# Gated linear recurrence block with RMS norms, Strassen products and output gate

A Trainium2 kernel in Tile, and a series of changes to it. Each change is traced through the code, then its result is given.

The kernel builds a list of units (a set of matmuls with load, add and split stages a fixed number of units ahead) and of hooks between them, then runs the list once in order. The large products (`w_in`, `w_out`, `w_gate`) are done as seven Strassen products `m1` to `m7`, with each fp32 operand split into a high and a low part on ScalarE and VectorE and summed in PSUM by `mm3`. Interleaved with the x products and the early y products, 8 channel blocks per half of the sequence run a convolution, two gates and a scan with tiles of the "chain" pool, which `swap` later closes to open the "sums" pool. Intermediate results go to DRAM by `put`, whose store on the Pool queue is issued some units later, and come back by loads on the SP queue; both queues keep the code's order. Semaphores follow from the recorded reads and writes of each tile.

## The inputs

The reference program's inputs, by name, type and shape:

~~~text
x: float32 [1, 1024, 2048]
p: float32 [1, 1, 1024, 256]
rel_bias: float32 [32, 16]
norm_pre: float32 [1, 2048]
norm_post: float32 [1, 2048]
ple_w_proj: float32 [1, 256, 2048]
ple_w_gate: float32 [1, 2048, 2048]
a_w_in: float32 [1, 2048, 4096]
a_conv_w: float32 [1, 4, 2048]
a_conv_b: float32 [1, 2048]
a_w_r: float32 [1, 8, 256, 256]
a_b_r: float32 [1, 8, 256]
a_w_i: float32 [1, 8, 256, 256]
a_b_i: float32 [1, 8, 256]
a_lam: float32 [1, 2048]
a_w_out: float32 [1, 2048, 2048]
b_w_in: float32 [0, 2048, 10240]
b_w_out: float32 [0, 1024, 2048]
c_w_in: float32 [0, 2048, 7216]
c_cmp_pos_k: float32 [0, 32, 128]
c_cmp_w1_k: float32 [0, 4096, 512]
c_cmp_w2_k: float32 [0, 512, 128]
c_cmp_pos_v: float32 [0, 32, 128]
c_cmp_w1_v: float32 [0, 4096, 512]
c_cmp_w2_v: float32 [0, 512, 128]
c_w_out: float32 [0, 2048, 2048]
~~~

## The kernel

This version passes the check below.

~~~python
from contextlib import ExitStack
import concourse.bass as bass
import concourse.tile as tile
from concourse import mybir
from concourse._compat import with_exitstack
from concourse.masks import make_identity
F32 = mybir.dt.float32
F32R = mybir.dt.float32r
AF = mybir.ActivationFunctionType
ALU = mybir.AluOpType
P = 128
D = 2048
S = 1024
T = 512
NH = S // T
NK = D // P
NB = 8
KH = NK // 2
PLE = 256
ACTS = 24
EARLY = 4
EPS = 1e-6
C_G1, C_G2, C_CB, C_BR, C_BI, C_LAM, C_CW = 0, 16, 32, 48, 64, 80, 96
OPERANDS = ("b11", "b21", "t2", "t3", "t4", "t1", "b22")
@with_exitstack
def trunk_kernel(ctx, tc, xT, pT, par, w_in, w_ri, w_out, w_gate, w_ple, out):
    nc = tc.nc
    const = ctx.enter_context(tc.tile_pool(name="const", bufs=1))
    acts = ctx.enter_context(tc.tile_pool(name="acts", bufs=ACTS))
    wp = ctx.enter_context(tc.tile_pool(name="wp", bufs=3))
    vecs = ctx.enter_context(tc.tile_pool(name="vecs", bufs=7))
    pairs = ctx.enter_context(tc.tile_pool(name="pairs", bufs=13))
    smalls = ctx.enter_context(tc.tile_pool(name="smalls", bufs=1))
    dram = ctx.enter_context(tc.tile_pool(name="dram", bufs=1, space=bass.MemoryType.DRAM))
    psum = ctx.enter_context(tc.tile_pool(name="psum", bufs=8, space=bass.MemoryType.PSUM))
    ctx.enter_context(tc.manual_schedule(engines={mybir.EngineType.SP, mybir.EngineType.Pool}))
    pools = {}
    def bank(name):
        return psum.tile([P, T], F32, tag="ps", name=name)
    def act(name, dtype=F32R, shape=(P, 2, T)):
        return acts.tile(list(shape), dtype, tag="a", name=name)
    def chain_tile(tag, name, shape=(P, 2, T), dtype=F32, bufs=1):
        return pools["a"].tile(list(shape), dtype, tag=tag, name=name, bufs=bufs)
    def pair(name):
        return pairs.tile([P, 2, T], F32, tag="t", name=name)
    def one(name):
        return vecs.tile([P, T], F32, tag="v", name=name)
    def small(tag, name):
        return smalls.tile([P, 4], F32, tag=tag, name=name)
    def spill(name, shape=(P, T)):
        return dram.tile(list(shape), F32, tag=name, name=name)
    cst = const.tile([P, 160], F32, name="cst")
    def col(base, i):
        return cst[:, base + i : base + i + 1]
    ident = const.tile([P, P], F32, name="ident")
    make_identity(nc, ident)
    ones = const.tile([P, 1], F32, name="ones")
    nc.vector.memset(ones, 1.0)
    xcar = const.tile([P, NK, 3], F32, name="xcar")
    hcar = const.tile([P, NK], F32, name="hcar")
    dk = const.tile([P, 2, NK], F32, name="dk")
    def softplus_consts():
        lam = cst[:, C_LAM : C_LAM + NK]
        t = [const.tile([P, NK], F32, name=f"sp{i}") for i in range(5)]
        nc.scalar.activation(t[0], lam, AF.Abs)
        nc.scalar.activation(t[1], t[0], AF.Sigmoid, scale=-1.0)
        nc.vector.tensor_scalar(t[2], t[1], -1.0, 2.0, ALU.mult, ALU.add)
        nc.vector.reciprocal(t[2], t[2])
        nc.vector.tensor_tensor(t[0], t[1], t[2], ALU.mult)
        nc.vector.tensor_tensor(t[1], t[0], t[0], ALU.mult)
        nc.vector.tensor_scalar(t[2], t[1], 1.0 / 17, 1.0 / 15, ALU.mult, ALU.add)
        for n in (13, 11, 9, 7, 5, 3, 1):
            nc.vector.tensor_tensor(t[2], t[2], t[1], ALU.mult)
            nc.vector.tensor_scalar(t[2], t[2], 1.0, 1.0 / n, ALU.mult, ALU.add)
        nc.vector.tensor_tensor(t[2], t[2], t[0], ALU.mult)
        nc.vector.tensor_scalar(t[3], lam, -1.0, 0.0, ALU.mult, ALU.max)
        nc.vector.scalar_tensor_tensor(t[4], t[2], 2.0, t[3], op0=ALU.mult, op1=ALU.add)
        nc.vector.tensor_scalar(dk[:, 0, :], t[4], 8.0, None, ALU.mult)
        nc.vector.tensor_scalar(dk[:, 1, :], t[4], -2.0, None, ALU.mult)
    def split(hi, lo, src):
        nc.scalar.activation(hi, src, AF.Copy)
        nc.vector.tensor_tensor(lo, src, hi.bitcast(F32), ALU.subtract)
    def raw_tile(name):
        return pairs.tile([P, 1024], F32, tag="t", name=name)
    def w_tiles(name, n=1024):
        return [wp.tile([P, 1024], F32R, tag=t, name=f"{t}{name}")[:, 0:n] for t in ("whi", "wlo")]
    def mm3(ps, whi, wlo, ahi, alo, start, stop, more=False):
        nc.tensor.matmul(ps, whi, ahi, start=start, stop=False, skip_group_check=more)
        nc.tensor.matmul(ps, whi, alo, start=False, stop=False, skip_group_check=more)
        nc.tensor.matmul(ps, wlo, ahi, start=False, stop=stop, skip_group_check=more)
    def rstd_a(acc, tag):
        ps = bank(f"ss_{tag}")
        for c in range(4):
            nc.tensor.matmul(ps[:, c : c + 1], acc[:, c * P : (c + 1) * P], ones, start=True, stop=True)
        v, s, r, t = (small(f"n{i}", f"n{i}_{tag}") for i in range(4))
        nc.vector.tensor_scalar(v, ps[:, 0:4], 1.0 / D, EPS, ALU.mult, ALU.add)
        nc.scalar.activation(s, v, AF.Sqrt)
        nc.vector.reciprocal(r, s)
        nc.vector.tensor_tensor(t, r, r, ALU.mult)
        nc.vector.tensor_tensor(t, t, v, ALU.mult)
        nc.vector.tensor_scalar(t, t, -0.5, 1.5, ALU.mult, ALU.add)
        nc.vector.tensor_tensor(r, r, t, ALU.mult)
        return r
    def rstd_b(r, h, tag):
        ps = bank(f"rb_{tag}")
        for c in range(4):
            nc.tensor.matmul(ps[:, c * P : (c + 1) * P], r[:, c : c + 1].to_broadcast([P, P]), ident,
                             start=True, stop=True)
        rb = one(f"rstd_{tag}")
        nc.vector.tensor_copy(rb, ps)
        return rb
    def square(src, first, h, tag):
        if first:
            st["acc", h] = one(f"acc_{tag}")
            nc.scalar.activation(st["acc", h], src, AF.Square)
        else:
            sq = one(f"sq_{tag}")
            nc.scalar.activation(sq, src, AF.Square)
            nc.vector.tensor_tensor(st["acc", h], st["acc", h], sq, ALU.add)
    steps = []
    st = {}
    def unit(mm, stages):
        steps.append({"mm": mm, "stages": stages})
    PRE, LOAD, ADD, PART = range(4)
    def do(f):
        steps.append({"do": f})
    def plain(src, name, mm, n=1024):
        u = {}
        def load():
            u["raw"] = raw_tile(f"raw_{name}")[:, 0:n]
            nc.sync.dma_start(u["raw"], src)
        def part():
            hi, lo = w_tiles(f"_{name}", n)
            split(hi, lo, u.pop("raw"))
            u["w"] = hi, lo
        unit(lambda: mm(u), [(4, LOAD, load), (3, PART, part)])
        return u
    late = {}
    now, n_spills = [0], [0]
    def later(k, f):
        late.setdefault(now[0] + k, []).append(f)
    def put(key, d, src, k=1):
        n_spills[0] += 1
        name = f"sp{n_spills[0]}"
        def store():
            t = spill(name, src.shape)
            nc.gpsimd.dma_start(t, src)
            d[key] = t
        later(k, store)
    ops = {}
    XSEQ = [k for j in range(2) for k in range(j, NK, 2)]
    def x0(k):
        return st["x0"][k // 2][:, k % 2]
    def x_split(k):
        x = x0(k)
        a = act(f"x_{k}")
        nc.scalar.activation(a[:, 0], x, AF.Copy, scale=col(C_G1, k))
        nc.vector.scalar_tensor_tensor(a[:, 1], x, col(C_G1, k), a[:, 0].bitcast(F32), op0=ALU.mult, op1=ALU.subtract)
        ops["x", ("b11", "b21")[k % 2], k // 2] = a
    def more_x(q):
        for k in XSEQ[4 * q : 4 * q + 4]:
            nc.sync.dma_start(x0(k), xT[0, :, k, :])
    def first_loads(us):
        st["x0"] = [act(f"x0_{i}", F32) for i in range(KH)]
        raws = [raw_tile(f"raw0_{i}")[:, 0:512] for i in range(EARLY)]
        for i, k in enumerate(XSEQ[0:4]):
            nc.sync.dma_start(x0(k), xT[0, :, k, :])
            if i < 2:
                c = slice(i * 256, (i + 1) * 256)
                nc.sync.dma_start(raws[0][:, c], w_in[0, 0, 0][:, c])
            if i == 0:
                nc.sync.dma_start(cst, par)
        for p in range(1, EARLY):
            nc.sync.dma_start(raws[p], w_in[p, 0, 0][:, 0:512])
            us[p]["raw"] = raws[p]
        hi, lo = w_tiles("_first", 512)
        for i, k in enumerate(XSEQ[0:4]):
            x_split(k)
            if i < 2:
                c = slice(i * 256, (i + 1) * 256)
                split(hi[:, c], lo[:, c], raws[0][:, c])
        us[0]["w"] = hi, lo
    def warm_up():
        zero = const.tile([P, T], mybir.dt.bfloat16, name="zero")
        nc.vector.memset(zero, 0.0)
        b = bank("warm")
        for _ in range(9):
            nc.tensor.matmul(b, zero[:, 0:P], zero, start=True, stop=True)
    def second_sum(i):
        xs = pair(f"x1_{i}")
        nc.sync.dma_start(xs, xT[1, :, 2 * i : 2 * i + 2, :])
        def use():
            for j in range(2):
                square(xs[:, j], i + j == 0, 1, f"x1_{2 * i + j}")
        return use
    xd, hs, gs = {}, {}, {}
    def xbp_tile(h, n):
        return chain_tile("xb", f"xbp{h}_{n}", (P, 2, T + 4), bufs=2)
    def block_load(n):
        st["xbp", 0, n] = xbp_tile(0, n)
        for s in range(2):
            nc.sync.dma_start(st["xbp", 0, n][:, s, 3 : T + 3], xd[2 * n + s])
    def block_conv(h, n):
        xbp = st.pop(("xbp", h, n))
        c = slice(2 * n, 2 * n + 2)
        if h == 0:
            nc.vector.memset(xbp[:, :, 0:3], 0.0)
            nc.vector.tensor_copy(xcar[:, c, :], xbp[:, :, T : T + 3])
        else:
            nc.vector.tensor_copy(xbp[:, :, 0:3], xcar[:, c, :])
        xc = chain_tile("xc", f"xc{h}_{n}")
        for s in range(2):
            ct = 2 * n + s
            nc.scalar.activation(xc[:, s], xbp[:, s, 3 : T + 3], AF.Identity, bias=col(C_CB, ct),
                                 scale=col(C_CW + 48, ct))
            for j in (2, 1, 0):
                nc.vector.scalar_tensor_tensor(xc[:, s], xbp[:, s, j : j + T], col(C_CW + 16 * j, ct), xc[:, s],
                                               op0=ALU.mult, op1=ALU.add)
        x2 = chain_tile("x2", f"x2{h}_{n}", (P, 2, 2, T), F32R)
        split(x2[:, 0], x2[:, 1], xc)
        st["xc", h, n], st["x2", h, n] = xc, x2
    def block_ri(h, n):
        plain(w_ri[n], f"ri{h}_{n}", lambda u: mm_ri(h, n, u.pop("w")))
    def mm_ri(h, n, w):
        hi, lo = w
        x2 = st.pop(("x2", h, n))
        banks = [[bank(f"ri{h}_{n}_{a}{b}") for b in range(2)] for a in range(2)]
        for ri in range(2):
            for dd in range(2):
                for k in range(2):
                    c0 = ri * 512 + k * 256 + dd * P
                    mm3(banks[ri][dd], hi[:, c0 : c0 + P], lo[:, c0 : c0 + P], x2[:, 0, k], x2[:, 1, k],
                        k == 0, k == 1)
        chain(h, n, banks)
    def chain(h, n, banks):
        rq = chain_tile("rq", f"rq{h}_{n}", (P, 3, 2, T))
        R, I, Q = (rq[:, j] for j in range(3))
        A2 = st.pop(("xc", h, n))
        for s in range(2):
            ct = 2 * n + s
            nc.scalar.activation(R[:, s], banks[0][s], AF.Sigmoid, bias=col(C_BR, ct))
            nc.scalar.activation(I[:, s], banks[1][s], AF.Sigmoid, bias=col(C_BI, ct))
        nc.vector.tensor_tensor(I, I, A2, ALU.mult)
        for s in range(2):
            nc.scalar.activation(Q[:, s], R[:, s], AF.Tanh, scale=dk[:, 0, 2 * n + s : 2 * n + s + 1])
        for s in range(2):
            ct = 2 * n + s
            nc.scalar.activation(R[:, s], R[:, s], AF.Exp, scale=dk[:, 1, ct : ct + 1])
        nc.scalar.activation(R, R, AF.Square)
        nc.scalar.activation(R, R, AF.Square)
        nc.scalar.activation(A2, R, AF.Square)
        nc.vector.scalar_tensor_tensor(Q, A2, 1.0, Q, op0=ALU.add, op1=ALU.mult)
        nc.scalar.activation(Q, Q, AF.Sqrt)
        nc.vector.tensor_tensor(I, I, Q, ALU.mult)
        for s in range(2):
            ct = 2 * n + s
            init = 0.0 if h == 0 else hcar[:, ct : ct + 1]
            nc.vector.tensor_tensor_scan(Q[:, s], R[:, s], I[:, s], init, ALU.mult, ALU.add)
        if h == 0:
            nc.vector.tensor_copy(hcar[:, 2 * n : 2 * n + 2], Q[:, :, T - 1])
            for s in range(2):
                put(2 * n + s, hs, Q[:, s], 6)
        else:
            g = gs.pop(n)
            nc.vector.tensor_tensor(g, Q, g, ALU.mult)
            for s in range(2):
                put((("b12", "b22")[s], n), yd, g[:, s], 5)
    yd = {}
    def sums_of(key, n, t, u, hold, kept):
        t1 = one(f"{key}t1_{n}")
        nc.vector.tensor_tensor(t1, u[:, 0], t[:, 0], ALU.subtract)
        nc.vector.tensor_tensor(u[:, 0], u[:, 0], u[:, 1], ALU.subtract)
        nc.vector.tensor_tensor(t[:, 0], t[:, 0], u[:, 0], ALU.subtract)
        nc.vector.tensor_tensor(t[:, 1], t[:, 0], t[:, 1], ALU.subtract)
        for name, v in (("t1", t1), ("t2", t[:, 0]), ("t3", u[:, 0]), ("t4", t[:, 1])):
            if name == kept:
                keep(key, name, n, v)
            else:
                put((name, n), hold, v)
    xo = {}
    def x_sums(n):
        t, u = pair(f"xt{n}"), pair(f"xu{n}")
        for h, v in ((0, t), (1, u)):
            nc.sync.dma_start(v, xT[h, :, 2 * n : 2 * n + 2, :])
        def use():
            for h, v in ((0, t), (1, u)):
                for s in range(2):
                    nc.vector.scalar_tensor_tensor(v[:, s], v[:, s], col(C_G1, 2 * n + s), st["rstd", h],
                                                   op0=ALU.mult, op1=ALU.mult)
            put(("b22", n), xo, u[:, 1])
            sums_of("x", n, t, u, xo, "t3")
        return use
    def y_sums(n):
        t, u = pair(f"yt{n}"), pair(f"yu{n}")
        for v, names in ((t, ("b11", "b21")), (u, ("b12", "b22"))):
            for s in range(2):
                nc.sync.dma_start(v[:, s], yd[names[s], n])
        return lambda: sums_of("y", n, t, u, yd, "t3")
    def keep(key, name, n, src):
        a = act(f"{key}_{name}{n}")
        if name == "b22":
            nc.scalar.activation(a[:, 0], src, AF.Copy, scale=-1.0)
            nc.vector.scalar_tensor_tensor(a[:, 1], src, -1.0, a[:, 0].bitcast(F32), op0=ALU.mult, op1=ALU.subtract)
        else:
            split(a[:, 0], a[:, 1], src)
        ops[key, name, n] = a
    def fetch(key, d, name, n):
        t = pair(f"f{key}{name}{n}")
        for j in range(2):
            nc.sync.dma_start(t[:, j], d[name, n + j])
        def use():
            for j in range(2):
                keep(key, name, n + j, t[:, j])
        return use
    A11, A12, A21, A22 = ((i, j) for i in range(2) for j in range(2))
    FIRST = {"m1": A11, "m2": A12, "m7": A11, "m4": A22, "m5": A21}
    ADDED = {"m7": A21, "m6": A22, "m3": A12, "m5": A22}
    grown = {}
    def product(key, w, p, name, mm, pre):
        u = {}
        def load():
            u["raw"] = raw_tile(f"{key}{p}_{name}")
            nc.sync.dma_start(u["raw"], w[(p, *FIRST[name])])
        def add():
            if name in ("m6", "m3"):
                u["raw"] = grown.pop((key, p))
            nc.gpsimd.dma_start(u["raw"], w[(p, *ADDED[name])], accum_op=ALU.add)
        def part():
            hi, lo = w_tiles(f"_{key}{p}{name}")
            raw = u.pop("raw")
            split(hi, lo, raw)
            u["w"] = hi, lo
            if name in ("m7", "m6"):
                grown[key, p] = raw
        stages = [(2 if name == "m6" else 3, PRE, pre), (3, PART, part)]
        if name in ("m1", "m2", "m4"):
            stages.append((4, LOAD, load))
        elif name in ("m6", "m3"):
            stages.append((5, ADD, add))
        else:
            stages += [(7, LOAD, load), (5, ADD, add)]
        unit(lambda: mm(u), stages)
    OPERAND = {"m1": "b11", "m2": "b21", "m6": "t2", "m7": "t3", "m4": "t4", "m5": "t1", "m3": "b22"}
    def mm_product(u, key, name, b, first):
        hi, lo = u.pop("w")
        for kk in range(KH):
            a = ops[key, OPERAND[name], kk]
            c = slice(kk * P, (kk + 1) * P)
            mm3(b, hi[:, c], lo[:, c], a[:, 0], a[:, 1], first and kk == 0, kk == KH - 1, not first)
    us = {}
    def products(key, w, orders, mm, pre, hooks, inserts=()):
        for at, (p, name) in enumerate(orders):
            product(key, w, p, name, lambda u, p=p, name=name: mm(u, p, name), lambda p=p, name=name: pre(p, name))
            for f in hooks.get(at, ()):
                do(f)
            for f in inserts[at] if at in inserts else ():
                f()
    def led(a, b, lead, ps):
        got, ps = [], list(ps)
        for i in range(len(ps) + lead):
            if i < len(ps):
                got.append((ps[i], a))
            if i >= lead:
                got.append((ps[i - lead], b))
        return got
    def grouped(ps, rest, last):
        got = led("m1", "m2", 2, rest)
        begin = len(got)
        for q in range(0, len(ps), 4):
            got += [(p, name) for name in ("m7", "m6", "m3") for p in ps[q : q + 4]]
        return got + last, begin, len(got)
    def strassen(key, w, orders, emit, hooks, early=None, park=False, inserts=()):
        banks, parked = {}, {}
        def u_tile(p):
            us[key, p] = pools["b"].tile([P, 2, T], F32, tag="u", name=f"u{key}{p}", bufs=NB)
        def pre(p, name):
            if name == "m6" and park:
                nc.sync.dma_start(us[key, p][:, 0], parked[p])
            if early:
                for i, h in {"m2": ((0, 0),), "m4": ((1, 0),), "m5": ((1, 1), (0, 1))}.get(name, ()):
                    early(p, i, h)
        def mm(u, p, name):
            if name == "m2":
                b = banks.pop(p)
                mm_product(u, key, name, b, False)
            else:
                b = bank(f"{key}{name}_{p}")
                mm_product(u, key, name, b, True)
            t = us.get((key, p))
            if name == "m1":
                banks[p] = b
                if park:
                    m1 = one(f"m1{key}{p}")
                    nc.scalar.activation(m1, b, AF.Copy)
                    put(p, parked, m1, 2)
                else:
                    u_tile(p)
                    nc.scalar.activation(us[key, p][:, 0], b, AF.Copy)
            elif name == "m2":
                emit(p, 0, 0, b, None)
            elif name == "m7":
                if park:
                    u_tile(p)
                nc.scalar.activation(us[key, p][:, 1], b, AF.Copy)
            elif name == "m6":
                nc.vector.tensor_tensor(t[:, 0], b, t[:, 0], ALU.subtract)
                nc.vector.tensor_tensor(t[:, 1], t[:, 0], t[:, 1], ALU.add)
            elif name == "m3":
                nc.vector.tensor_tensor(t[:, 0], t[:, 0], b, ALU.add)
            elif name == "m4":
                emit(p, 1, 0, b, t[:, 1])
            elif name == "m5":
                emit(p, 1, 1, b, t[:, 1])
                emit(p, 0, 1, b, t[:, 0])
        products(key, w, orders, mm, pre, hooks, inserts)
    m1d, ud, xbank, h0 = {}, {}, {}, {}
    def x_pre(p, name):
        if name == "m6":
            nc.sync.dma_start(us["x", p][:, 0], m1d[p])
        elif name == "m4":
            us["x", p] = pair(f"ul{p}")
            nc.sync.dma_start(us["x", p], ud[p])
            h0[p] = one(f"h0_{p}")
            nc.sync.dma_start(h0[p], hs[p])
    def x_m1(p, b):
        t = one(f"m1x{p}")
        if p < EARLY:
            nc.scalar.activation(t, b, AF.Copy)
        else:
            nc.vector.tensor_tensor(t, b, st["rstd", 0], ALU.mult)
        put(p, m1d, t, 2)
    def x_c11(p, b):
        t = one(f"xb0_{p}")
        nc.vector.tensor_tensor(t, b, st["rstd", 0], ALU.mult)
        put(p, xd, t, 2)
    def x_mm(u, p, name):
        if name == "m2":
            b = xbank.pop(p)
            mm_product(u, "x", name, b, False)
        else:
            b = bank(f"x{name}_{p}")
            mm_product(u, "x", name, b, True)
        t, n, s = us.get(("x", p)), p // 2, p % 2
        if name == "m1":
            xbank[p] = b
            x_m1(p, b)
        elif name == "m2":
            x_c11(p, b)
        elif name == "m7":
            t = us["x", p] = pair(f"ux{p}")
            nc.scalar.activation(t[:, 1], b, AF.Copy)
        elif name == "m6":
            if p < EARLY:
                nc.vector.tensor_tensor(t[:, 0], t[:, 0], st["rstd", 0], ALU.mult)
            nc.vector.tensor_tensor(t[:, 0], b, t[:, 0], ALU.subtract)
            nc.vector.tensor_tensor(t[:, 1], t[:, 0], t[:, 1], ALU.add)
        elif name == "m3":
            nc.vector.tensor_tensor(t[:, 0], t[:, 0], b, ALU.add)
            put(p, ud, us.pop(("x", p)), 2)
        elif name == "m4":
            g = one(f"g0_{p}")
            nc.vector.tensor_tensor(g, t[:, 1], b, ALU.subtract)
            nc.scalar.activation(b, g, AF.Sigmoid)
            nc.vector.tensor_tensor(g, g, b, ALU.mult)
            nc.vector.tensor_tensor(g, g, h0.pop(p), ALU.mult)
            put((("b11", "b21")[s], n), yd, g)
        elif name == "m5":
            if s == 0:
                gs[n] = pair(f"g{n}")
                st["xbp", 1, n] = xbp_tile(1, n)
            g = gs[n][:, s]
            nc.vector.scalar_tensor_tensor(st["xbp", 1, n][:, s, 3 : T + 3], t[:, 0], -1.0, b, op0=ALU.mult,
                                           op1=ALU.subtract)
            nc.vector.tensor_tensor(g, t[:, 1], b, ALU.add)
            nc.scalar.activation(b, g, AF.Sigmoid)
            nc.vector.tensor_tensor(g, g, b, ALU.mult)
            us.pop(("x", p))
    zd = {}
    def emit_z(p, i, h, b, part):
        if h == 1:
            z = part
            if i == 1:
                nc.vector.tensor_tensor(z, part, b, ALU.add)
            else:
                nc.vector.scalar_tensor_tensor(z, part, -1.0, b, op0=ALU.mult, op1=ALU.subtract)
        else:
            z = one(f"z{p}{i}")
            if part is None:
                nc.scalar.activation(z, b, AF.Copy)
            else:
                nc.vector.tensor_tensor(z, part, b, ALU.subtract)
            put((p, i), zd, z)
        seen = st.setdefault(("nz", h), 0)
        st["nz", h] = seen + 1
        square(z, seen == 0, h, f"z{h}_{p}{i}")
    hd = {}
    def make_h(h, p, z, x):
        for s in range(2):
            nc.vector.scalar_tensor_tensor(z[:, s], z[:, s], col(C_G2, 2 * p + s), st["rstd2", h], op0=ALU.mult,
                                           op1=ALU.mult)
        nc.vector.tensor_tensor(z, z, x, ALU.add)
        for s in range(2):
            put((h, 2 * p + s), hd, z[:, s])
    def h_first(n):
        z, x = pair(f"zr{n}"), pair(f"xr0_{n}")
        for i in range(2):
            nc.sync.dma_start(z[:, i], zd.pop((n, i)))
        nc.sync.dma_start(x, xT[0, :, 2 * n : 2 * n + 2, :])
        def use():
            make_h(0, n, z, x)
            keep("h", "b11", n, z[:, 0])
            keep("h", "b21", n, z[:, 1])
        return use
    hold = {}
    def h_second(n):
        x, h0 = pair(f"xr1_{n}"), one(f"hr{n}")
        nc.sync.dma_start(x, xT[1, :, 2 * n : 2 * n + 2, :])
        nc.sync.dma_start(h0, hd[0, 2 * n])
        def use():
            z = us.pop(("y", n))
            make_h(1, n, z, x)
            nc.vector.tensor_tensor(x[:, 0], z[:, 0], z[:, 1], ALU.subtract)
            nc.vector.tensor_tensor(x[:, 1], h0, x[:, 0], ALU.subtract)
            put(("t2", n), hold, x[:, 1])
            keep("h", "t3", n, x[:, 0])
        return use
    def h_one(name, n):
        t = pair(f"h{name}_{n}")
        for j, src in enumerate({"t1": (hd[1, 2 * n], hd[0, 2 * n]), "t4": (hold["t2", n], hd[0, 2 * n + 1])}[name]):
            nc.sync.dma_start(t[:, j], src)
        def use():
            nc.vector.tensor_tensor(t[:, 0], t[:, 0], t[:, 1], ALU.subtract)
            keep("h", name, n, t[:, 0])
        return use
    pa, pd = {}, {}
    def load_p(h):
        for k in range(2):
            t = one(f"ps{h}_{k}")
            nc.sync.dma_start(t, pT[h, :, k])
            a = act(f"p{h}_{k}")
            split(a[:, 0], a[:, 1], t)
            pa[h, k] = a
    def mm_ple(u, i):
        hi, lo = u.pop("w")
        for dd in range(4):
            dt = 4 * i + dd
            for h in range(NH):
                b = bank(f"pp{h}_{dt}")
                for k in range(2):
                    c = slice(k * 512 + dd * P, k * 512 + (dd + 1) * P)
                    mm3(b, hi[:, c], lo[:, c], pa[h, k][:, 0], pa[h, k][:, 1], k == 0, k == 1)
                t = one(f"pp{h}_{dt}")
                if h == 0:
                    nc.scalar.activation(t, b, AF.Copy)
                else:
                    nc.vector.tensor_copy(t, b)
                put((h, dt), pd, t)
    outs = {}
    def early_out(p, i, h):
        dt = 2 * p + i
        o = outs[dt, h] = pair(f"o{dt}_{h}")
        nc.sync.dma_start(o[:, 0], pd[h, dt])
        nc.sync.dma_start(o[:, 1], hd[h, dt])
    def emit_out(p, i, h, b, part):
        dt = 2 * p + i
        o, sg = outs.pop((dt, h)), one(f"sg{dt}_{h}")
        if part is None:
            nc.scalar.activation(sg, b, AF.Sigmoid)
        else:
            nc.vector.tensor_tensor(sg, part, b, ALU.subtract if h == 0 else ALU.add)
            nc.scalar.activation(sg, sg, AF.Sigmoid, scale=-1.0 if (i, h) == (0, 1) else 1.0)
        nc.vector.tensor_tensor(sg, sg, o[:, 0], ALU.mult)
        nc.vector.tensor_tensor(sg, sg, o[:, 1], ALU.add)
        later(1, lambda: nc.gpsimd.dma_start(out[h, :, dt, :], sg))
    def norm_x(h):
        st["r1"] = rstd_a(st["acc", h], f"x{h}")
    def norm_x2(h):
        st["rstd", h] = rstd_b(st["r1"], h, f"x{h}")
    hooks = {}
    def hook(at, f):
        hooks.setdefault(at, []).append(f)
    def spread(at, every, fs):
        for i, f in enumerate(fs):
            got = []
            hook(int(at + i * every), lambda f=f, got=got: got.append(f()))
            hook(int(at + i * every) + 1, lambda got=got: got.pop()())
    def fetches(key, d, name):
        return [lambda n=n: fetch(key, d, name, n) for n in range(0, KH, 2)]
    first, waiting = [], []
    def half_unit(i):
        j, half, p = i // (2 * EARLY), i // EARLY % 2, i % EARLY
        u = {}
        first.append(u)
        def load():
            if i % 4 == 0:
                more_x(i // 4)
            u["raw"] = raw_tile(f"xf{i}")[:, 0:512]
            nc.sync.dma_start(u["raw"], w_in[p, 0, j][:, half * 512 : (half + 1) * 512])
        def part():
            hi, lo = w_tiles(f"_xf{i}", 512)
            split(hi, lo, u.pop("raw"))
            u["w"] = hi, lo
        def mm():
            hi, lo = u.pop("w")
            b = xbank[p] = xbank[p] if p in xbank else bank(f"xf_{p}")
            for c in range(4):
                a = ops["x", ("b11", "b21")[j], 4 * half + c]
                cc = slice(c * P, (c + 1) * P)
                mm3(b, hi[:, cc], lo[:, cc], a[:, 0], a[:, 1], j + half + c == 0, half == 1 and c == 3, j == 1)
            if half == 1:
                if j == 0:
                    x_m1(p, b)
                else:
                    waiting.append(lambda b=xbank.pop(p): x_c11(p, b))
        stages = []
        if i >= EARLY:
            stages.append((4, LOAD, load))
        if i:
            stages.append((2, PART, part))
        unit(mm, stages)
    for i in range(4 * EARLY):
        half_unit(i)
        if i + 4 < NK:
            do(lambda i=i: x_split(XSEQ[i + 4]))
        for k in range(int(i * 1.3), min(int((i + 1) * 1.3), NK)):
            do(lambda k=k: square(x0(XSEQ[k]), k == 0, 0, f"x0_{k}"))
        if i == 14:
            do(lambda: norm_x(0))
    do(lambda: norm_x2(0))
    do(lambda: [f() for f in waiting])
    do(softplus_consts)
    orders, o2, o3 = grouped(range(NK), range(EARLY, NK), led("m4", "m5", 2, range(NK)))
    spread(0, 0.6, [lambda i=i: second_sum(i) for i in range(KH)])
    hook(6, lambda: norm_x(1))
    hook(7, lambda: norm_x2(1))
    spread(7, 1.8, [lambda n=n: x_sums(n) for n in range(KH)])
    spread(o2 - 1, 0.75, fetches("x", xo, "t2"))
    spread(o2 + 2, 0.75, fetches("x", xo, "b22"))
    spread(o3 - 7, 1, fetches("x", xo, "t4"))
    spread(o3 - 3, 1, fetches("x", xo, "t1"))
    end = len(orders)
    inserts, inserts_b, hooks_b = {}, {}, {}
    def at(o, f, inserted=False):
        d = (inserts if inserted else hooks) if o < end else (inserts_b if inserted else hooks_b)
        d.setdefault(o if o < end else o - end, []).append(f)
    for name, places in (("b11", (-13, -11, -8, -4)), ("b21", (-3, -3, -2, -1))):
        for f, o in zip(fetches("y", yd, name), places):
            got = []
            at(end + o, lambda f=f, got=got: got.append(f()))
            at(end + o + 1, lambda got=got: got.pop()())
    for h in range(NH):
        for n in range(NB):
            o = o2 - 4 + int(5.4 * n) if h == 0 else o3 + 5 + int(4.1 * n)
            if h == 0:
                at(o, lambda n=n: block_load(n))
            at(o + 2, lambda h=h, n=n: block_conv(h, n))
            at(o + 6, lambda h=h, n=n: block_ri(h, n), True)
    at(o + 6, lambda: do(lambda: pools["swap"]()), True)
    products("x", w_in, orders, x_mm, x_pre, hooks, inserts)
    hooks = hooks_b
    def norm_z1(h):
        st["rz"] = rstd_a(st["acc", h], f"z{h}")
    def norm_z2(h):
        st["rstd2", h] = rstd_b(st["rz"], h, f"z{h}")
    orders, o2, o3 = grouped(range(NB), range(NB), [(p, "m4") for p in range(NB)])
    spread(1, 1.7, [lambda n=n: y_sums(n) for n in range(KH)])
    spread(o2 - 1, 0.75, fetches("y", yd, "t2"))
    spread(o2 + 2, 0.75, fetches("y", yd, "b22"))
    spread(o3 - 7, 1, fetches("y", yd, "t4"))
    spread(o3, 1, fetches("y", yd, "t1"))
    hook(len(orders) - 2, lambda: load_p(0))
    hook(len(orders) - 1, lambda: load_p(1))
    strassen("y", w_out, orders, emit_z, hooks, park=True, inserts=inserts_b)
    begun_h = []
    def h_firsts(ns):
        for use in begun_h:
            use()
        begun_h[:] = [h_first(n) for n in ns]
    for i in range(4):
        plain(w_ple[i], f"ple{i}", lambda u, i=i: mm_ple(u, i))
        if i == 0:
            do(lambda: norm_z1(0))
        if i == 1:
            do(lambda: norm_z2(0))
        if i > 0:
            do(lambda i=i: h_firsts((2 * i - 2, 2 * i - 1)))
    hooks = {}
    hook(0, lambda: h_firsts((6, 7)))
    hook(1, lambda: h_firsts(()))
    strassen("y", w_out, [(p, "m5") for p in range(NB)], emit_z, hooks)
    orders, o2, o3 = grouped(range(NB), range(NB), led("m4", "m5", 2, range(NB)))
    hooks = {}
    hook(1, lambda: norm_z1(1))
    hook(2, lambda: norm_z2(1))
    spread(2, 1.4, [lambda n=n: h_second(n) for n in range(KH)])
    spread(o2 - 1, 0.75, fetches("h", hold, "t2"))
    spread(o2 + 2, 0.75, [lambda n=n: fetch("h", {("b22", k): hd[1, 2 * k + 1] for k in (n, n + 1)}, "b22", n) for n in range(0, KH, 2)])
    spread(o3 - 8, 0.5, [lambda n=n: h_one("t4", n) for n in range(KH)])
    spread(o3 - 4, 0.5, [lambda n=n: h_one("t1", n) for n in range(KH)])
    strassen("h", w_gate, orders, emit_out, hooks, early_out, True)
    units = [s for s in steps if "mm" in s]
    begun = {}
    for j, s in enumerate(units):
        for ahead, rank, f in s["stages"]:
            begun.setdefault(max(0, j - ahead), []).append((rank, j, f))
    with ExitStack() as after:
        def opened(name):
            return tc.tile_pool(name=name, bufs=1, reuse_waits="tile")
        chain_pool = ExitStack()
        pools["a"] = chain_pool.enter_context(opened("chain"))
        def swap():
            chain_pool.close()
            pools["b"] = after.enter_context(opened("sums"))
        pools["swap"] = swap
        warm_up()
        first_loads(first)
        for s in steps:
            if "do" in s:
                s["do"]()
                continue
            at = now[0]
            for f in late.pop(at, ()):
                f()
            for rank, j, f in sorted(begun.pop(at, ()), key=lambda b: b[:2]):
                f()
            s["mm"]()
            now[0] += 1
        for at in sorted(late):
            for f in late.pop(at):
                f()
_NAMES = ["xT", "pT", "par", "w_in", "w_ri", "w_out", "w_gate", "w_ple"]
def _layout(i):
    import numpy as np
    def blocks(w):
        return w.reshape(KH, 2, P, NB, 2, P).transpose(3, 4, 1, 2, 0, 5).reshape(NB, 2, 2, P, KH * P)
    def cols(v):
        return v.reshape(-1, P).T
    x, p = i["x"][0], i["p"][0, 0]
    a = {
        "xT": x.reshape(NH, T, NK, P).transpose(0, 3, 2, 1),
        "pT": p.reshape(NH, T, 2, P).transpose(0, 3, 2, 1),
        "par": np.concatenate(
            [cols(i[k][0].reshape(-1)) for k in ("norm_pre", "norm_post", "a_conv_b", "a_b_r", "a_b_i", "a_lam")]
            + [cols(i["a_conv_w"][0, j]) for j in range(4)], axis=1),
        "w_in": i["a_w_in"][0].reshape(KH, 2, P, 2, NK, P).transpose(4, 3, 1, 2, 0, 5).reshape(NK, 2, 2, P, KH * P),
        "w_ri": np.stack([i["a_w_r"][0], i["a_w_i"][0]], axis=1).reshape(NB, 2, 2, P, 256)
        .transpose(0, 3, 1, 2, 4).reshape(NB, P, 1024),
        "w_out": blocks(i["a_w_out"][0]),
        "w_gate": blocks(i["ple_w_gate"][0]),
        "w_ple": i["ple_w_proj"][0].reshape(2, P, 4, 512).transpose(2, 1, 0, 3).reshape(4, P, 1024),
    }
    return {k: np.ascontiguousarray(v) for k, v in a.items()}
def kernel(**inputs):
    import numpy as np
    import concourse.bacc as bacc
    from concourse.bass_utils import run_bass_kernel_spmd
    arrays = _layout({k: np.asarray(v) for k, v in inputs.items()})
    nc = bacc.Bacc("TRN2", target_bir_lowering=False, num_devices=1, dynamic_dma_scratch_size=2048)
    args = [
        nc.dram_tensor(f"in_{n}", arrays[n].shape, mybir.dt.from_np(arrays[n].dtype), kind="ExternalInput").ap()
        for n in _NAMES
    ]
    args.append(nc.dram_tensor("out_t", (NH, P, NK, T), F32, kind="ExternalOutput").ap())
    with tile.TileContext(nc) as tc:
        trunk_kernel(tc, *args)
    r = run_bass_kernel_spmd(nc, [{f"in_{n}": arrays[n] for n in _NAMES}], core_ids=[0])
    o = r.results[0]["out_t"]
    return np.ascontiguousarray(o.transpose(0, 3, 2, 1)).reshape(1, S, D)
~~~

## The check

Each version is built for the chip and then run in the instruction-level simulator with its race detector on. The run must end, and the outputs must be finite and agree with the reference within bounds. A version can fail by a data race (a PSUM bank conflict among them), a semaphore race, a deadlock, NaN or inf, wrong values, a read of memory that it has not written, or a refusal by the build. The simulator fills memory that was never written with NaN and refuses most reads of bytes that still belong to an earlier tile. Tile gives a tile its slot at its first write; tiles of one tag take their slots in the order in which the code first writes them, while other ready work may be reordered; a deadlock over slots is found when the kernel is built.

## Change 1, to the kernel above

~~~diff
--- before.py
+++ after.py
@@ -141,12 +141,11 @@
         late.setdefault(now[0] + k, []).append(f)
     def put(key, d, src, k=1):
         n_spills[0] += 1
-        name = f"sp{n_spills[0]}"
-        def store():
-            t = spill(name, src.shape)
+        t = d[key] = spill(f"sp{n_spills[0]}", src.shape)
+        if k:
+            later(k, lambda: nc.gpsimd.dma_start(t, src))
+        else:
             nc.gpsimd.dma_start(t, src)
-            d[key] = t
-        later(k, store)
     ops = {}
     XSEQ = [k for j in range(2) for k in range(j, NK, 2)]
     def x0(k):
~~~

The change makes put create the spill tile and set d[key] at the call, leaving only the store DMA to later. Two things are to be checked: whether every read through d[key] is issued after the deferred store that fills that tile, and whether each spill tile, now created ahead of its first write, has a tag of its own.

Before the diff, `store()` was the only line that set `d[key]`, so every lookup in the kernel above already stands behind its store. The diff moves no `put` call, delay or lookup: all calls have `k` of 1, 2, 5 or 6, and the DMA enters the same `late` list at the same unit. The closest pair is block 7 of half 1. Its unit follows order 7 of y, its `put(..., 5)` fires at the start of order 12's unit, and `y_sums(7)` loads in the hook behind that unit, `int(1 + 1.7 * 7)` being 12. The store is recorded first, so the SP load waits on its completion semaphore, the order that the Trainium skill's page "DMA: Bandwidth & Descriptors" requires.

`n_spills[0]` rises before each `spill`, and the name is also the tag. So each tag has one tile. No two spill tiles share a tag, so early creation takes nothing from another tile. `t` and `src` are locals of one call, so no closure sees a later value.

Verdict: it passes the check.

Result: the version passed the check.

## Change 2, on top of change 1

~~~diff
--- before.py
+++ after.py
@@ -217,12 +217,12 @@
                                                op0=ALU.mult, op1=ALU.add)
         x2 = chain_tile("x2", f"x2{h}_{n}", (P, 2, 2, T), F32R)
         split(x2[:, 0], x2[:, 1], xc)
-        st["xc", h, n], st["x2", h, n] = xc, x2
+        st["xc", h], st["x2", h] = xc, x2
     def block_ri(h, n):
         plain(w_ri[n], f"ri{h}_{n}", lambda u: mm_ri(h, n, u.pop("w")))
     def mm_ri(h, n, w):
         hi, lo = w
-        x2 = st.pop(("x2", h, n))
+        x2 = st["x2", h]
         banks = [[bank(f"ri{h}_{n}_{a}{b}") for b in range(2)] for a in range(2)]
         for ri in range(2):
             for dd in range(2):
@@ -234,7 +234,7 @@
     def chain(h, n, banks):
         rq = chain_tile("rq", f"rq{h}_{n}", (P, 3, 2, T))
         R, I, Q = (rq[:, j] for j in range(3))
-        A2 = st.pop(("xc", h, n))
+        A2 = st.pop(("xc", h))
         for s in range(2):
             ct = 2 * n + s
             nc.scalar.activation(R[:, s], banks[0][s], AF.Sigmoid, bias=col(C_BR, ct))
@@ -258,12 +258,12 @@
         if h == 0:
             nc.vector.tensor_copy(hcar[:, 2 * n : 2 * n + 2], Q[:, :, T - 1])
             for s in range(2):
-                put(2 * n + s, hs, Q[:, s], 6)
+                put(2 * n + s, hs, Q[:, s], 4)
         else:
             g = gs.pop(n)
             nc.vector.tensor_tensor(g, Q, g, ALU.mult)
             for s in range(2):
-                put((("b12", "b22")[s], n), yd, g[:, s], 5)
+                put((("b12", "b22")[s], n), yd, g[:, s], 4)
     yd = {}
     def sums_of(key, n, t, u, hold, kept):
         t1 = one(f"{key}t1_{n}")
@@ -363,11 +363,18 @@
                 got.append((ps[i - lead], b))
         return got
     def grouped(ps, rest, last):
+        ps = list(ps)
         got = led("m1", "m2", 2, rest)
-        begin = len(got)
-        for q in range(0, len(ps), 4):
-            got += [(p, name) for name in ("m7", "m6", "m3") for p in ps[q : q + 4]]
-        return got + last, begin, len(got)
+        got = got[:-2] + [(ps[0], "m7")] + got[-2:]
+        begin = len(got) - 3
+        for i in range(1, len(ps) + 2):
+            for at, name in ((i, "m7"), (i - 1, "m6"), (i - 2, "m3")):
+                if 0 <= at < len(ps):
+                    got.append((ps[at], name))
+            if i == len(ps):
+                third = len(got)
+                got.append(last[0])
+        return got + last[1:], begin, third
     def strassen(key, w, orders, emit, hooks, early=None, park=False, inserts=()):
         banks, parked = {}, {}
         def u_tile(p):
@@ -391,7 +398,7 @@
                 if park:
                     m1 = one(f"m1{key}{p}")
                     nc.scalar.activation(m1, b, AF.Copy)
-                    put(p, parked, m1, 2)
+                    put(p, parked, m1)
                 else:
                     u_tile(p)
                     nc.scalar.activation(us[key, p][:, 0], b, AF.Copy)
@@ -427,11 +434,11 @@
             nc.scalar.activation(t, b, AF.Copy)
         else:
             nc.vector.tensor_tensor(t, b, st["rstd", 0], ALU.mult)
-        put(p, m1d, t, 2)
+        put(p, m1d, t)
     def x_c11(p, b):
         t = one(f"xb0_{p}")
         nc.vector.tensor_tensor(t, b, st["rstd", 0], ALU.mult)
-        put(p, xd, t, 2)
+        put(p, xd, t)
     def x_mm(u, p, name):
         if name == "m2":
             b = xbank.pop(p)
@@ -455,7 +462,7 @@
             nc.vector.tensor_tensor(t[:, 1], t[:, 0], t[:, 1], ALU.add)
         elif name == "m3":
             nc.vector.tensor_tensor(t[:, 0], t[:, 0], b, ALU.add)
-            put(p, ud, us.pop(("x", p)), 2)
+            put(p, ud, us.pop(("x", p)))
         elif name == "m4":
             g = one(f"g0_{p}")
             nc.vector.tensor_tensor(g, t[:, 1], b, ALU.subtract)
@@ -635,8 +642,8 @@
     spread(7, 1.8, [lambda n=n: x_sums(n) for n in range(KH)])
     spread(o2 - 1, 0.75, fetches("x", xo, "t2"))
     spread(o2 + 2, 0.75, fetches("x", xo, "b22"))
-    spread(o3 - 7, 1, fetches("x", xo, "t4"))
-    spread(o3 - 3, 1, fetches("x", xo, "t1"))
+    spread(o3 - 5, 1, fetches("x", xo, "t4"))
+    spread(o3 - 1, 1, fetches("x", xo, "t1"))
     end = len(orders)
     inserts, inserts_b, hooks_b = {}, {}, {}
     def at(o, f, inserted=False):
@@ -649,13 +656,13 @@
             at(end + o + 1, lambda got=got: got.pop()())
     for h in range(NH):
         for n in range(NB):
-            o = o2 - 4 + int(5.4 * n) if h == 0 else o3 + 5 + int(4.1 * n)
+            o = o2 - 4 + int(5.4 * n) if h == 0 else o3 + 6 + int(4.6 * n)
             if h == 0:
                 at(o, lambda n=n: block_load(n))
             at(o + 2, lambda h=h, n=n: block_conv(h, n))
-            at(o + 6, lambda h=h, n=n: block_ri(h, n), True)
-    at(o + 6, lambda: do(lambda: pools["swap"]()), True)
+            at(o + 4, lambda h=h, n=n: block_ri(h, n), True)
     products("x", w_in, orders, x_mm, x_pre, hooks, inserts)
+    do(lambda: pools["swap"]())
     hooks = hooks_b
     def norm_z1(h):
         st["rz"] = rstd_a(st["acc", h], f"z{h}")
@@ -665,11 +672,11 @@
     spread(1, 1.7, [lambda n=n: y_sums(n) for n in range(KH)])
     spread(o2 - 1, 0.75, fetches("y", yd, "t2"))
     spread(o2 + 2, 0.75, fetches("y", yd, "b22"))
-    spread(o3 - 7, 1, fetches("y", yd, "t4"))
+    spread(o3 - 5, 1, fetches("y", yd, "t4"))
     spread(o3, 1, fetches("y", yd, "t1"))
     hook(len(orders) - 2, lambda: load_p(0))
     hook(len(orders) - 1, lambda: load_p(1))
-    strassen("y", w_out, orders, emit_z, hooks, park=True, inserts=inserts_b)
+    strassen("y", w_out, orders, emit_z, hooks, inserts=inserts_b)
     begun_h = []
     def h_firsts(ns):
         for use in begun_h:
@@ -687,15 +694,15 @@
     hook(0, lambda: h_firsts((6, 7)))
     hook(1, lambda: h_firsts(()))
     strassen("y", w_out, [(p, "m5") for p in range(NB)], emit_z, hooks)
-    orders, o2, o3 = grouped(range(NB), range(NB), led("m4", "m5", 2, range(NB)))
+    orders, o2, o3 = grouped(range(NB), range(NB), led("m4", "m5", 1, range(NB)))
     hooks = {}
     hook(1, lambda: norm_z1(1))
     hook(2, lambda: norm_z2(1))
     spread(2, 1.4, [lambda n=n: h_second(n) for n in range(KH)])
     spread(o2 - 1, 0.75, fetches("h", hold, "t2"))
     spread(o2 + 2, 0.75, [lambda n=n: fetch("h", {("b22", k): hd[1, 2 * k + 1] for k in (n, n + 1)}, "b22", n) for n in range(0, KH, 2)])
-    spread(o3 - 8, 0.5, [lambda n=n: h_one("t4", n) for n in range(KH)])
-    spread(o3 - 4, 0.5, [lambda n=n: h_one("t1", n) for n in range(KH)])
+    spread(o3 - 5, 0.6, [lambda n=n: h_one("t4", n) for n in range(KH)])
+    spread(o3 - 1, 0.6, [lambda n=n: h_one("t1", n) for n in range(KH)])
     strassen("h", w_gate, orders, emit_out, hooks, early_out, True)
     units = [s for s in steps if "mm" in s]
     begun = {}
~~~

The change interleaves m7, m6 and m3, retimes blocks, stores and fetches, moves swap to the end of the x products, and drops parking for y. Two things are to be checked: whether every chain_tile call and use for half 1 precedes swap closing chain_pool, and whether h_one has put all "t4" and "t1" operands in ops before the first m4 and m5 of w_gate.

`grouped` now gives x `o3` = 71 and `end` = 104. Block n of half 1 starts at `o3 + 6 + int(4.6 * n)`, takes `xc` and `x2` at +2 and `rq` at +4; for n = 5 that is 100, 102 and 104. `at` files 104 under `inserts_b[0]`, so the product of block 5 follows the first y unit. `do(lambda: pools["swap"]())` stands behind order 103 and ahead of y. It runs `chain_pool.close()`, and `pools["a"]` still names that closed pool. After y's first `m1`, `mm_ri(1, 5)` calls `chain`, whose `chain_tile("rq", ...)` is the first request to the closed pool, and the build refuses it.

For w_gate the first `m4` stands at `o3` = 39 and, with lead 1, the first `m5` at 42. Hooks run after their unit. `int(34 + 0.6 * 7)` is 38, so `ops["h", "t4", 7]` is set in hook 39, behind that `m4`; "t1" for n = 5 to 7 is set in hooks 42 and 43, behind that `m5`. These missing keys are a second fault, but w_gate is traced after y, so the closed pool is met first.

Verdict: the build refuses it.

Result: the version was refused by the build.

~~~text
AssertionError: assertion failed: !self.released
  line 222, in <lambda>: plain(w_ri[n], f"ri{h}_{n}", lambda u: mm_ri(h, n, u.pop("w")))
  line 233, in mm_ri: chain(h, n, banks)
  line 235, in chain: rq = chain_tile("rq", f"rq{h}_{n}", (P, 3, 2, T))
  line 43, in chain_tile: return pools["a"].tile(list(shape), dtype, tag=tag, name=name, bufs=bufs)
~~~

## Change 3, on top of change 1

~~~diff
--- before.py
+++ after.py
@@ -217,12 +217,12 @@
                                                op0=ALU.mult, op1=ALU.add)
         x2 = chain_tile("x2", f"x2{h}_{n}", (P, 2, 2, T), F32R)
         split(x2[:, 0], x2[:, 1], xc)
-        st["xc", h, n], st["x2", h, n] = xc, x2
+        st["xc", h], st["x2", h] = xc, x2
     def block_ri(h, n):
         plain(w_ri[n], f"ri{h}_{n}", lambda u: mm_ri(h, n, u.pop("w")))
     def mm_ri(h, n, w):
         hi, lo = w
-        x2 = st.pop(("x2", h, n))
+        x2 = st["x2", h]
         banks = [[bank(f"ri{h}_{n}_{a}{b}") for b in range(2)] for a in range(2)]
         for ri in range(2):
             for dd in range(2):
@@ -234,7 +234,7 @@
     def chain(h, n, banks):
         rq = chain_tile("rq", f"rq{h}_{n}", (P, 3, 2, T))
         R, I, Q = (rq[:, j] for j in range(3))
-        A2 = st.pop(("xc", h, n))
+        A2 = st.pop(("xc", h))
         for s in range(2):
             ct = 2 * n + s
             nc.scalar.activation(R[:, s], banks[0][s], AF.Sigmoid, bias=col(C_BR, ct))
@@ -258,12 +258,12 @@
         if h == 0:
             nc.vector.tensor_copy(hcar[:, 2 * n : 2 * n + 2], Q[:, :, T - 1])
             for s in range(2):
-                put(2 * n + s, hs, Q[:, s], 6)
+                put(2 * n + s, hs, Q[:, s], 4)
         else:
             g = gs.pop(n)
             nc.vector.tensor_tensor(g, Q, g, ALU.mult)
             for s in range(2):
-                put((("b12", "b22")[s], n), yd, g[:, s], 5)
+                put((("b12", "b22")[s], n), yd, g[:, s], 4)
     yd = {}
     def sums_of(key, n, t, u, hold, kept):
         t1 = one(f"{key}t1_{n}")
@@ -363,11 +363,18 @@
                 got.append((ps[i - lead], b))
         return got
     def grouped(ps, rest, last):
+        ps = list(ps)
         got = led("m1", "m2", 2, rest)
-        begin = len(got)
-        for q in range(0, len(ps), 4):
-            got += [(p, name) for name in ("m7", "m6", "m3") for p in ps[q : q + 4]]
-        return got + last, begin, len(got)
+        got = got[:-2] + [(ps[0], "m7")] + got[-2:]
+        begin = len(got) - 3
+        for i in range(1, len(ps) + 2):
+            for at, name in ((i, "m7"), (i - 1, "m6"), (i - 2, "m3")):
+                if 0 <= at < len(ps):
+                    got.append((ps[at], name))
+            if i == len(ps):
+                third = len(got)
+                got.append(last[0])
+        return got + last[1:], begin, third
     def strassen(key, w, orders, emit, hooks, early=None, park=False, inserts=()):
         banks, parked = {}, {}
         def u_tile(p):
@@ -391,7 +398,7 @@
                 if park:
                     m1 = one(f"m1{key}{p}")
                     nc.scalar.activation(m1, b, AF.Copy)
-                    put(p, parked, m1, 2)
+                    put(p, parked, m1)
                 else:
                     u_tile(p)
                     nc.scalar.activation(us[key, p][:, 0], b, AF.Copy)
@@ -427,11 +434,11 @@
             nc.scalar.activation(t, b, AF.Copy)
         else:
             nc.vector.tensor_tensor(t, b, st["rstd", 0], ALU.mult)
-        put(p, m1d, t, 2)
+        put(p, m1d, t)
     def x_c11(p, b):
         t = one(f"xb0_{p}")
         nc.vector.tensor_tensor(t, b, st["rstd", 0], ALU.mult)
-        put(p, xd, t, 2)
+        put(p, xd, t)
     def x_mm(u, p, name):
         if name == "m2":
             b = xbank.pop(p)
@@ -455,7 +462,7 @@
             nc.vector.tensor_tensor(t[:, 1], t[:, 0], t[:, 1], ALU.add)
         elif name == "m3":
             nc.vector.tensor_tensor(t[:, 0], t[:, 0], b, ALU.add)
-            put(p, ud, us.pop(("x", p)), 2)
+            put(p, ud, us.pop(("x", p)))
         elif name == "m4":
             g = one(f"g0_{p}")
             nc.vector.tensor_tensor(g, t[:, 1], b, ALU.subtract)
@@ -635,8 +642,8 @@
     spread(7, 1.8, [lambda n=n: x_sums(n) for n in range(KH)])
     spread(o2 - 1, 0.75, fetches("x", xo, "t2"))
     spread(o2 + 2, 0.75, fetches("x", xo, "b22"))
-    spread(o3 - 7, 1, fetches("x", xo, "t4"))
-    spread(o3 - 3, 1, fetches("x", xo, "t1"))
+    spread(o3 - 5, 1, fetches("x", xo, "t4"))
+    spread(o3 - 1, 1, fetches("x", xo, "t1"))
     end = len(orders)
     inserts, inserts_b, hooks_b = {}, {}, {}
     def at(o, f, inserted=False):
@@ -649,13 +656,13 @@
             at(end + o + 1, lambda got=got: got.pop()())
     for h in range(NH):
         for n in range(NB):
-            o = o2 - 4 + int(5.4 * n) if h == 0 else o3 + 5 + int(4.1 * n)
+            o = o2 - 4 + int(5.4 * n) if h == 0 else o3 + 6 + int(4.3 * n)
             if h == 0:
                 at(o, lambda n=n: block_load(n))
             at(o + 2, lambda h=h, n=n: block_conv(h, n))
-            at(o + 6, lambda h=h, n=n: block_ri(h, n), True)
-    at(o + 6, lambda: do(lambda: pools["swap"]()), True)
+            at(o + 4, lambda h=h, n=n: block_ri(h, n), True)
     products("x", w_in, orders, x_mm, x_pre, hooks, inserts)
+    do(lambda: pools["swap"]())
     hooks = hooks_b
     def norm_z1(h):
         st["rz"] = rstd_a(st["acc", h], f"z{h}")
@@ -665,7 +672,7 @@
     spread(1, 1.7, [lambda n=n: y_sums(n) for n in range(KH)])
     spread(o2 - 1, 0.75, fetches("y", yd, "t2"))
     spread(o2 + 2, 0.75, fetches("y", yd, "b22"))
-    spread(o3 - 7, 1, fetches("y", yd, "t4"))
+    spread(o3 - 5, 1, fetches("y", yd, "t4"))
     spread(o3, 1, fetches("y", yd, "t1"))
     hook(len(orders) - 2, lambda: load_p(0))
     hook(len(orders) - 1, lambda: load_p(1))
@@ -694,8 +701,8 @@
     spread(2, 1.4, [lambda n=n: h_second(n) for n in range(KH)])
     spread(o2 - 1, 0.75, fetches("h", hold, "t2"))
     spread(o2 + 2, 0.75, [lambda n=n: fetch("h", {("b22", k): hd[1, 2 * k + 1] for k in (n, n + 1)}, "b22", n) for n in range(0, KH, 2)])
-    spread(o3 - 8, 0.5, [lambda n=n: h_one("t4", n) for n in range(KH)])
-    spread(o3 - 4, 0.5, [lambda n=n: h_one("t1", n) for n in range(KH)])
+    spread(o3 - 5, 0.5, [lambda n=n: h_one("t4", n) for n in range(KH)])
+    spread(o3 - 1, 0.5, [lambda n=n: h_one("t1", n) for n in range(KH)])
     strassen("h", w_gate, orders, emit_out, hooks, early_out, True)
     units = [s for s in steps if "mm" in s]
     begun = {}
~~~

The change interleaves m7, m6 and m3, shortens store delays, retimes blocks and fetches, drops n from the xc and x2 keys, and runs swap after the x products. Two things are to be checked: whether st["x2", h] still holds block n when mm_ri(h, n) reads it, and whether the last block_conv and chain calls of half 1 allocate from pools["a"] before swap closes it.

`block_conv(h, n)` sets `st["x2", h]` at o + 2 and `mm_ri(h, n)` reads it at o + 4. The next block of the same half starts at least 4 orders later in half 1 and 5 in half 0, so its `block_conv` comes no sooner than o + 6. The two halves have separate keys. The entry still holds block n when it is read.

The new `grouped` gives x `o3` = 71 and 104 orders. Half-1 blocks start at `77 + int(4.3 * n)`. Block 5 starts at 98, with its `block_conv` at 100 and its product at 102, both inside x. Block 6 starts at 77 + 25 = 102, so its `block_conv` falls at 104, which equals `end`, and `at` files it under `hooks_b[0]`, behind y's first unit. `do(lambda: pools["swap"]())` now stands directly after `products("x", ...)`, so it runs before any y step and `chain_pool.close()` releases the pool. `swap` sets only `pools["b"]`; `pools["a"]` still names the closed pool. `block_conv(1, 6)` then asks it for `chain_tile("xc", ...)`, and the build refuses.

Verdict: the build refuses it.

Result: the version was refused by the build.

~~~text
AssertionError: assertion failed: !self.released
  line 725, in trunk_kernel: s["do"]()
  line 662, in <lambda>: at(o + 2, lambda h=h, n=n: block_conv(h, n))
  line 210, in block_conv: xc = chain_tile("xc", f"xc{h}_{n}")
  line 43, in chain_tile: return pools["a"].tile(list(shape), dtype, tag=tag, name=name, bufs=bufs)
~~~

## Change 4, on top of change 1

~~~diff
--- before.py
+++ after.py
@@ -217,12 +217,12 @@
                                                op0=ALU.mult, op1=ALU.add)
         x2 = chain_tile("x2", f"x2{h}_{n}", (P, 2, 2, T), F32R)
         split(x2[:, 0], x2[:, 1], xc)
-        st["xc", h, n], st["x2", h, n] = xc, x2
+        st["xc", h], st["x2", h] = xc, x2
     def block_ri(h, n):
         plain(w_ri[n], f"ri{h}_{n}", lambda u: mm_ri(h, n, u.pop("w")))
     def mm_ri(h, n, w):
         hi, lo = w
-        x2 = st.pop(("x2", h, n))
+        x2 = st["x2", h]
         banks = [[bank(f"ri{h}_{n}_{a}{b}") for b in range(2)] for a in range(2)]
         for ri in range(2):
             for dd in range(2):
@@ -234,7 +234,7 @@
     def chain(h, n, banks):
         rq = chain_tile("rq", f"rq{h}_{n}", (P, 3, 2, T))
         R, I, Q = (rq[:, j] for j in range(3))
-        A2 = st.pop(("xc", h, n))
+        A2 = st.pop(("xc", h))
         for s in range(2):
             ct = 2 * n + s
             nc.scalar.activation(R[:, s], banks[0][s], AF.Sigmoid, bias=col(C_BR, ct))
@@ -258,12 +258,12 @@
         if h == 0:
             nc.vector.tensor_copy(hcar[:, 2 * n : 2 * n + 2], Q[:, :, T - 1])
             for s in range(2):
-                put(2 * n + s, hs, Q[:, s], 6)
+                put(2 * n + s, hs, Q[:, s], 4)
         else:
             g = gs.pop(n)
             nc.vector.tensor_tensor(g, Q, g, ALU.mult)
             for s in range(2):
-                put((("b12", "b22")[s], n), yd, g[:, s], 5)
+                put((("b12", "b22")[s], n), yd, g[:, s], 4)
     yd = {}
     def sums_of(key, n, t, u, hold, kept):
         t1 = one(f"{key}t1_{n}")
@@ -363,11 +363,18 @@
                 got.append((ps[i - lead], b))
         return got
     def grouped(ps, rest, last):
+        ps = list(ps)
         got = led("m1", "m2", 2, rest)
-        begin = len(got)
-        for q in range(0, len(ps), 4):
-            got += [(p, name) for name in ("m7", "m6", "m3") for p in ps[q : q + 4]]
-        return got + last, begin, len(got)
+        got = got[:-2] + [(ps[0], "m7")] + got[-2:]
+        begin = len(got) - 3
+        for i in range(1, len(ps) + 2):
+            for at, name in ((i, "m7"), (i - 1, "m6"), (i - 2, "m3")):
+                if 0 <= at < len(ps):
+                    got.append((ps[at], name))
+            if i == len(ps):
+                third = len(got)
+                got.append(last[0])
+        return got + last[1:], begin, third
     def strassen(key, w, orders, emit, hooks, early=None, park=False, inserts=()):
         banks, parked = {}, {}
         def u_tile(p):
@@ -391,7 +398,7 @@
                 if park:
                     m1 = one(f"m1{key}{p}")
                     nc.scalar.activation(m1, b, AF.Copy)
-                    put(p, parked, m1, 2)
+                    put(p, parked, m1)
                 else:
                     u_tile(p)
                     nc.scalar.activation(us[key, p][:, 0], b, AF.Copy)
@@ -455,7 +462,7 @@
             nc.vector.tensor_tensor(t[:, 1], t[:, 0], t[:, 1], ALU.add)
         elif name == "m3":
             nc.vector.tensor_tensor(t[:, 0], t[:, 0], b, ALU.add)
-            put(p, ud, us.pop(("x", p)), 2)
+            put(p, ud, us.pop(("x", p)))
         elif name == "m4":
             g = one(f"g0_{p}")
             nc.vector.tensor_tensor(g, t[:, 1], b, ALU.subtract)
@@ -635,8 +642,8 @@
     spread(7, 1.8, [lambda n=n: x_sums(n) for n in range(KH)])
     spread(o2 - 1, 0.75, fetches("x", xo, "t2"))
     spread(o2 + 2, 0.75, fetches("x", xo, "b22"))
-    spread(o3 - 7, 1, fetches("x", xo, "t4"))
-    spread(o3 - 3, 1, fetches("x", xo, "t1"))
+    spread(o3 - 5, 1, fetches("x", xo, "t4"))
+    spread(o3 - 1, 1, fetches("x", xo, "t1"))
     end = len(orders)
     inserts, inserts_b, hooks_b = {}, {}, {}
     def at(o, f, inserted=False):
@@ -649,12 +656,12 @@
             at(end + o + 1, lambda got=got: got.pop()())
     for h in range(NH):
         for n in range(NB):
-            o = o2 - 4 + int(5.4 * n) if h == 0 else o3 + 5 + int(4.1 * n)
+            o = o2 - 4 + int(5.4 * n) if h == 0 else o3 + 6 + int(4.3 * n)
             if h == 0:
                 at(o, lambda n=n: block_load(n))
             at(o + 2, lambda h=h, n=n: block_conv(h, n))
-            at(o + 6, lambda h=h, n=n: block_ri(h, n), True)
-    at(o + 6, lambda: do(lambda: pools["swap"]()), True)
+            at(o + 4, lambda h=h, n=n: block_ri(h, n), True)
+    at(o + 4, lambda: do(lambda: pools["swap"]()), True)
     products("x", w_in, orders, x_mm, x_pre, hooks, inserts)
     hooks = hooks_b
     def norm_z1(h):
@@ -665,7 +672,7 @@
     spread(1, 1.7, [lambda n=n: y_sums(n) for n in range(KH)])
     spread(o2 - 1, 0.75, fetches("y", yd, "t2"))
     spread(o2 + 2, 0.75, fetches("y", yd, "b22"))
-    spread(o3 - 7, 1, fetches("y", yd, "t4"))
+    spread(o3 - 5, 1, fetches("y", yd, "t4"))
     spread(o3, 1, fetches("y", yd, "t1"))
     hook(len(orders) - 2, lambda: load_p(0))
     hook(len(orders) - 1, lambda: load_p(1))
@@ -694,8 +701,8 @@
     spread(2, 1.4, [lambda n=n: h_second(n) for n in range(KH)])
     spread(o2 - 1, 0.75, fetches("h", hold, "t2"))
     spread(o2 + 2, 0.75, [lambda n=n: fetch("h", {("b22", k): hd[1, 2 * k + 1] for k in (n, n + 1)}, "b22", n) for n in range(0, KH, 2)])
-    spread(o3 - 8, 0.5, [lambda n=n: h_one("t4", n) for n in range(KH)])
-    spread(o3 - 4, 0.5, [lambda n=n: h_one("t1", n) for n in range(KH)])
+    spread(o3 - 5, 0.5, [lambda n=n: h_one("t4", n) for n in range(KH)])
+    spread(o3 - 1, 0.5, [lambda n=n: h_one("t1", n) for n in range(KH)])
     strassen("h", w_gate, orders, emit_out, hooks, early_out, True)
     units = [s for s in steps if "mm" in s]
     begun = {}
~~~

The change interleaves m7, m6 and m3, retimes blocks, stores and fetches, drops n from the xc and x2 keys, and keeps swap after the last block. Two things are to be checked: whether swap falls after the last chain and before the first u_tile of y, and whether each half-1 g store into yd is issued before y_sums reads it.

`grouped` gives x `o3` = 71 and `end` = 104. Block 7 of half 1 starts at 77 + `int(4.3 * 7)` = 107, so its product is inserted at 111, that is `inserts_b[7]`. The `at` call for `swap` uses the same position and is registered after it, so the list appends the block's unit first and `swap` second. `chain` for block 7 has then made its last `chain_tile` call, and its results lie in the `pairs` tile `g`. With `park=True`, y calls `u_tile` only at `m7`, and the first `m7` is order 14. Order 7 comes before it.

The products of blocks 6 and 7 follow orders 2 and 7 of y, so they are y units 3 and 9. `put(..., 4)` issues their stores at units 7 and 13, which are orders 6 and 11. `y_sums(6)` and `y_sums(7)` load in hooks 11 and 12, after those stores are recorded. Block 5, inserted after x order 102, stores at order 2, ahead of hook 9; blocks 0 to 4 store before y begins. Each load thus has a recorded writer to wait for. The retimed "t4" and "t1" operands are kept behind the last `m7` and the last `m6`, whose operand slots they take, and ahead of their first use: in w_gate by hooks 38 and 42, with the first `m4` at order 39 and the first `m5` at 43.

Verdict: it passes the check.

Result: the version passed the check.

## Change 5, on top of change 4

~~~diff
--- before.py
+++ after.py
@@ -434,11 +434,11 @@
             nc.scalar.activation(t, b, AF.Copy)
         else:
             nc.vector.tensor_tensor(t, b, st["rstd", 0], ALU.mult)
-        put(p, m1d, t, 2)
+        put(p, m1d, t)
     def x_c11(p, b):
         t = one(f"xb0_{p}")
         nc.vector.tensor_tensor(t, b, st["rstd", 0], ALU.mult)
-        put(p, xd, t, 2)
+        put(p, xd, t)
     def x_mm(u, p, name):
         if name == "m2":
             b = xbank.pop(p)
@@ -672,7 +672,7 @@
     spread(1, 1.7, [lambda n=n: y_sums(n) for n in range(KH)])
     spread(o2 - 1, 0.75, fetches("y", yd, "t2"))
     spread(o2 + 2, 0.75, fetches("y", yd, "b22"))
-    spread(o3 - 5, 1, fetches("y", yd, "t4"))
+    spread(o3 - 7, 1, fetches("y", yd, "t4"))
     spread(o3, 1, fetches("y", yd, "t1"))
     hook(len(orders) - 2, lambda: load_p(0))
     hook(len(orders) - 1, lambda: load_p(1))
@@ -701,8 +701,8 @@
     spread(2, 1.4, [lambda n=n: h_second(n) for n in range(KH)])
     spread(o2 - 1, 0.75, fetches("h", hold, "t2"))
     spread(o2 + 2, 0.75, [lambda n=n: fetch("h", {("b22", k): hd[1, 2 * k + 1] for k in (n, n + 1)}, "b22", n) for n in range(0, KH, 2)])
-    spread(o3 - 5, 0.5, [lambda n=n: h_one("t4", n) for n in range(KH)])
-    spread(o3 - 1, 0.5, [lambda n=n: h_one("t1", n) for n in range(KH)])
+    spread(o3 - 8, 0.5, [lambda n=n: h_one("t4", n) for n in range(KH)])
+    spread(o3 - 4, 0.5, [lambda n=n: h_one("t1", n) for n in range(KH)])
     strassen("h", w_gate, orders, emit_out, hooks, early_out, True)
     units = [s for s in steps if "mm" in s]
     begun = {}
~~~

The change stores the m1d and xd spills one unit later instead of two, and begins the y "t4" and the h "t4" and "t1" fetches three units earlier or, for y, two. Two things are to be checked: whether acts slots for "t4" are freed by m7 products that can run without it, and whether the 13 pairs slots cover the fetched tiles held meanwhile.

Before "t4" the 24 `acts` slots hold "t3", "t2" and "b22", 8 each. In both y and w_gate the last `m7` is order 34, and its end frees the "t3" slots. The first `keep` of "t4" is in hook 33 for y and hook 32 for w_gate, so those writes wait for that `m7`. It waits for nothing behind them: its raw tile is loaded at order 27, added to at 29 and split at 31, and "t3" was kept by hook 13. In w_gate "t1" is kept in hooks 36 to 39, on slots that the last `m6`, order 37, frees; that product is split at 34. The first `m4` is order 39, behind every "t4" keep, and the first `m5` is order 43, behind every "t1" keep.

When order 35 of w_gate begins, `pairs` holds 8 "t4" tiles, the raw tiles of products 6 and 7 and the first `m4` raw: 11 of 13. The last `m6` has its `parked` load issued there, ahead of the first "t1" load, so a later SP wait for a pair blocks neither freeing product. In y only 4 "t4" pairs are fetched.

Verdict: it passes the check.

Result: the version passed the check.

## Change 6, on top of change 4

~~~diff
--- before.py
+++ after.py
@@ -434,11 +434,11 @@
             nc.scalar.activation(t, b, AF.Copy)
         else:
             nc.vector.tensor_tensor(t, b, st["rstd", 0], ALU.mult)
-        put(p, m1d, t, 2)
+        put(p, m1d, t)
     def x_c11(p, b):
         t = one(f"xb0_{p}")
         nc.vector.tensor_tensor(t, b, st["rstd", 0], ALU.mult)
-        put(p, xd, t, 2)
+        put(p, xd, t)
     def x_mm(u, p, name):
         if name == "m2":
             b = xbank.pop(p)
@@ -656,7 +656,7 @@
             at(end + o + 1, lambda got=got: got.pop()())
     for h in range(NH):
         for n in range(NB):
-            o = o2 - 4 + int(5.4 * n) if h == 0 else o3 + 6 + int(4.3 * n)
+            o = o2 - 4 + int(5.4 * n) if h == 0 else o3 + 6 + int(4.6 * n)
             if h == 0:
                 at(o, lambda n=n: block_load(n))
             at(o + 2, lambda h=h, n=n: block_conv(h, n))
~~~

The change stores the m1d and xd spills after one unit instead of two, and spaces the half-1 blocks by 4.6 products instead of 4.3. Two things are to be checked: whether swap, which follows the last block, still precedes the first u_tile of y, and whether the last block's stores into yd["b12", 7] and yd["b22", 7] are issued before y_sums(7) loads them.

Block 7 of half 1 starts at 77 + `int(4.6 * 7)` = 109, so its product is inserted at 113, which is `inserts_b[9]` because `end` is 104. `swap` is registered after it at the same position. With `park=True` the first `u_tile` of y is at the first `m7`, order 14, so `swap` still precedes it.

The products of blocks 5, 6 and 7 are inserted after y orders 0, 4 and 9. Counting them, block 7 is y unit 12, and orders 10, 11, 12 and 13 are units 13, 14, 15 and 16. `put((("b12", "b22")[s], n), yd, g[:, s], 4)` therefore issues the stores at unit 16, the start of order 13. `y_sums(7)` loads in hook `int(1 + 1.7 * 7)` = 12, directly after unit 15. `put` has already entered the tiles in `yd`, so the lookup succeeds, but no write is recorded yet and the load gets no wait. It reads DRAM that was never written, which the simulator fills with NaN.

Verdict: it produces NaN or inf.

Result: the version produced NaN or inf.

~~~text
NonfiniteError: sp152_6431 has 65536 nan elements, 100%
~~~
